# Two-layer transformer trunk with attention, dense feed-forward and routed experts

A Trainium2 kernel in raw Bass, and a series of changes to it. Each change is traced through the code, then its result is given.

The kernel runs two attention layers, a dense feed-forward block and eight routed experts on 256 tokens, with one instruction stream per engine and hand-written semaphores. The sync queue streams weight units of 2048 columns into slots of `raw`; the scalar engine copies each unit into `whi` (counted by `hi_rdy`), the vector engine forms the remainder in `wlo` (`lo_rdy`), and the tensor engine multiplies with both and counts `w_used`. Both `whi` and `wlo` hold three units, so the scalar engine refills a unit only after the `w_used` count of its last use. In attention, scores go to PSUM banks 0 to 3, the vector engine adds the bias and takes maxima, and the scalar engine exponentiates. For each expert the kernel gathers tokens with a one-hot matmul, runs 42 weight units, and scatters the result back into `acc`.

## The inputs

The reference program's inputs, by name, type and shape:

~~~text
x: float32 [1, 256, 1024]
e_w_in: float32 [1, 1024, 2312]
e_b_forget: float32 [1, 8]
e_sinks: float32 [1, 8]
e_w_out: float32 [1, 1024, 1024]
e_ln1_g: float32 [1, 1024]
e_ln1_b: float32 [1, 1024]
e_w_gate: float32 [1, 1024, 2816]
e_w_up: float32 [1, 1024, 2816]
e_w_down: float32 [1, 2816, 1024]
e_ln2_g: float32 [1, 1024]
e_ln2_b: float32 [1, 1024]
o_w_in: float32 [1, 1024, 3072]
o_lambda_q1: float32 [1, 64]
o_lambda_k1: float32 [1, 64]
o_lambda_q2: float32 [1, 64]
o_lambda_k2: float32 [1, 64]
o_subln_g: float32 [1, 128]
o_w_out: float32 [1, 1024, 1024]
o_ln1_g: float32 [1, 1024]
o_ln1_b: float32 [1, 1024]
o_w_router: float32 [1, 1024, 8]
o_w_gate: float32 [1, 8, 1024, 3584]
o_w_up: float32 [1, 8, 1024, 3584]
o_w_down: float32 [1, 8, 3584, 1024]
o_ln2_g: float32 [1, 1024]
o_ln2_b: float32 [1, 1024]
~~~

## The kernel

This version passes the check below. Parts that the changes do not touch are left out, as marked.

~~~python
from contextlib import ExitStack
import numpy as np
import concourse.bass as bass
from concourse import mybir
ALU = mybir.AluOpType
ACT = mybir.ActivationFunctionType
AX_X = mybir.AxisListType.X
F32 = mybir.dt.float32
F32R = mybir.dt.float32r
I32 = mybir.dt.int32
P = 128
D = 1024
TOK = 256
TB = TOK // P
KT = D // P
CHUNK = 64
DH = 64
HEADS = 8
A_Q, A_KV, B_W = 512, 128, 512
D_FF = 2816
N_EXP = 8
D_FFE = 3584
ALPHA = 4.0 ** 0.25
EPS = 1e-5
LAMBDA_INIT = 0.8 - 0.6 * float(np.exp(-0.3))
BIG = 3.0e38
UNIT = 2048
FC = D_FF // 256
EC = D_FFE // 512
U_IN_E, U_OUT, U_FFN, U_IN_O = 10, 4, 3 * FC, 12
K_OUT_E = U_IN_E
K_FFN = K_OUT_E + U_OUT
K_IN_O = K_FFN + U_FFN
K_OUT_O = K_IN_O + U_IN_O
N_DENSE = K_OUT_O + U_OUT
PER_EXP = 6 * EC
SPLIT_AHEAD = 3
N_MOE = N_EXP * PER_EXP
N_PASS0 = N_MOE + SPLIT_AHEAD
DENSE_SLOTS = 7
SLOTS = 14
assert N_DENSE % DENSE_SLOTS == 0 and PER_EXP % SLOTS == 0
assert N_DENSE % SPLIT_AHEAD == 0 and PER_EXP % SPLIT_AHEAD == 0
FFN_ORDER = []
# ... lines 45 to 47 left out
EXP_ORDER = []
# ... lines 49 to 53 left out
C_ID, C_TRI, C_QS, C_IOTA, C_REV, C_END = 0, 128, 384, 388, 516, 524
BIAS_W = 384
B_A, B_B, B_C, B_END = 0, 384, 768, 1152
GROUPS = [("A", 0, 0), ("A", 1, 0), ("B", 0, 0), ("B", 1, 0),
          ("C", 0, 0), ("C", 0, 1), ("C", 1, 0), ("C", 1, 1)]
TR_BEFORE = [0]
for _g in GROUPS:
    TR_BEFORE.append(TR_BEFORE[-1] + 2 * (_g[1] + 1))
def slope(h):
    return 2.0 ** (-(h + 1))
def dense_slot(k):
    if k < N_DENSE:
        return k % DENSE_SLOTS, k // DENSE_SLOTS + 1
    return moe_slot(k - N_DENSE)
def moe_slot(m):
    s = (m + DENSE_SLOTS) % SLOTS
    return s, (N_DENSE // DENSE_SLOTS if s < DENSE_SLOTS else 0) + m // SLOTS + 1
def trunk(nc, x_in, w_dense, w_moe, cst, bias_cst, vec_rows, sinks, b_forget, lam_rows, subln, w_router, out):
    with ExitStack() as ctx:
        def sb(name, shape, dt=F32):
            return ctx.enter_context(nc.sbuf_tensor(name, shape, dt))
        def sem(name):
            return ctx.enter_context(nc.semaphore(name))
        raw = sb("raw", [P, SLOTS * UNIT])
        whi = sb("whi", [P, SPLIT_AHEAD, UNIT], F32R)
        wlo = sb("wlo", [P, SPLIT_AHEAD, UNIT], F32R)
        x = sb("x", [P, TB, D])
        acc = sb("acc", [P, TB, D])
        xth = sb("xth", [P, KT, TOK], F32R)
        xtl = sb("xtl", [P, KT, TOK], F32R)
        hth = sb("hth", [P, 512], F32R)
        htl = sb("htl", [P, 512], F32R)
# ... lines 86 to 88 left out
        wrh = sb("wrh", [P, KT, N_EXP], F32R)
        wrl = sb("wrl", [P, KT, N_EXP], F32R)
        mx = sb("mx", [P, 2, 8])
        negm = sb("negm", [P, 2, 8])
        sm = sb("sm", [P, 2, 8])
        den = sb("den", [P, 2, 8])
        rec = sb("rec", [P, 2, 8])
        snk = sb("snk", [P, 3, 8])
        logf = sb("logf", [P, TB, 8])
        stats = sb("stats", [P, TB, 2, 6])
        mv = sb("mv", [P, TB, 2])
        var = sb("var", [P, 2, 8])
        std = sb("std", [P, 2, 8])
        eps = sb("eps", [P, 1])
        lam = sb("lam", [P, 4])
        posm = sb("posm", [P, TB, 17])
        gates = sb("gates", [P, TB, 17])
        flag = sb("flag", [1, 1], I32)
        extra = raw[:, DENSE_SLOTS * UNIT:]
        qa = extra[:, 0:1024].rearrange("p (b t) -> p b t", t=TOK)
        ka = extra[:, 1024:1536].rearrange("p (b t) -> p b t", t=TOK)
        qb = extra[:, 1536:2560].rearrange("p (b t) -> p b t", t=TOK)
        kb = extra[:, 2560:3584].rearrange("p (b t) -> p b t", t=TOK)
        ve = extra[:, 3584:4864].rearrange("p (t n) -> p t n", t=TB)
        cumt = extra[:, 4864:5120]
        ncumt = extra[:, 5120:5376]
        fz = extra[:, 5376:5520].rearrange("p (i n) -> p i n", n=16)
        qo = extra[:, 0:2048].rearrange("p (b t) -> p b t", t=TOK)
        ko = extra[:, 2048:4096].rearrange("p (b t) -> p b t", t=TOK)
        vo = extra[:, 4096:6144].rearrange("p (t n) -> p t n", t=TB)
        S = [extra[:, 6144 + 2048 * i:8192 + 2048 * i].rearrange("p (h n) -> p h n", h=8) for i in range(2)]
        PT = [extra[:, 10240 + 2048 * i:12288 + 2048 * i].rearrange("p (k n) -> p k n", k=2) for i in range(2)]
        gb_extra = extra[:, 12288:14336].rearrange("p (i n) -> p i n", i=2)
        gb_last = raw[:, 0:2048].rearrange("p (i n) -> p i n", i=2)
        bias = work[:, 0:B_END]
        wr_raw = work[:, B_END:B_END + 64].rearrange("p (k n) -> p k n", n=8)
        sub_g = work[:, B_END + 64:B_END + 192]
        lam_in = work[:, B_END + 192:B_END + 384].rearrange("p (i n) -> p i n", n=DH)
        lam_in2 = sb("lam_in2", [P, DH])
        y = work[:, 0:1024]
        ohot = work[:, 1024:1280].rearrange("p (t s) -> p t s", t=TB)
        ohot_t = work[:, 1280:1536]
        rt = [htmp[:, 16 * i:16 * i + 16].rearrange("p (t n) -> p t n", t=TB) for i in range(16)]
        r1 = [htmp[:, 256 + 2 * i:258 + 2 * i] for i in range(8)]
        ident = con[:, C_ID:C_ID + 128]
        tri = con[:, C_TRI:C_TRI + 128]
        ones = con[:, C_TRI + 128:C_TRI + 256]
        iota = con[:, C_IOTA:C_IOTA + 128]
        revidx = con[:, C_REV:C_REV + 8]
        ps = [ctx.enter_context(nc.psum_tensor(f"ps{i}", [P, 512], F32)) for i in range(8)]
        loaded = [sem(f"loaded{i}") for i in range(SLOTS)]
        c_in = sem("consts_in")
        x_in_s = sem("x_in")
# ... lines 142 to 150 left out
        in_ev = sem("proj_evacuated")
        s_ps = sem("scores_in_psum")
        s_max = sem("scores_biased")
        neg_rdy = sem("negmax_ready")
# ... lines 155 to 161 left out
        fg_s = sem("forget_scalar")
        cum_ps = sem("cum_in_psum")
        cum_rdy = sem("cum_ready")
        lam_v = sem("lambda_sums")
        lam_s = sem("lambda_exps")
# ... lines 167 to 181 left out
        m_ps = sem("expert_gate_up_in_psum")
        m_silu = sem("expert_silu")
        m_h = sem("expert_hidden")
        m_tr = sem("expert_hidden_t_in_psum")
        m_hi = sem("expert_hidden_hi")
        m_lo = sem("expert_hidden_lo")
        ga_ps = sem("gathered_in_psum")
        ga_hi = sem("gathered_hi")
        ga_lo = sem("gathered_lo")
        oh_rdy = sem("onehot_ready")
        oht_ps = sem("onehot_t_in_psum")
        oht_rdy = sem("onehot_t_ready")
        ye_rdy = sem("expert_out_ready")
        sc_ps = sem("scattered_in_psum")
        sc_acc = sem("scattered_added")
        dve_self = sem("vector_chain")
        act_self = sem("scalar_chain")
        stored = sem("stored")
        SCORE_ORDER = (0, 2, 1, 3, 4, 6, 5, 7)
        def score_at(h):
            return ps[2 * (h % 2) + h // 4], (h // 2 % 2) * 256
        def unit(t, j):
            return t[:, j % SPLIT_AHEAD, :]
        def as_cols(t, j):
            return unit(t, j).rearrange("p (k n) -> p k n", k=KT)
        def as_rows(t, j):
            return unit(t, j).rearrange("p (k n) -> p k n", k=2)
        def as_half(t, j):
            return unit(t, j).rearrange("p (k n) -> p k n", k=4)
        def yb(tb, n):
            return ps[4 + 2 * tb + n]
        block = ctx.enter_context(nc.Block())
        @block.sync
        def _(sp):
            def load(src, s):
                sp.dma_start(raw[:, s * UNIT:(s + 1) * UNIT], src).then_inc(loaded[s], 16)
            sp.dma_start(x[:, :, :], x_in.rearrange("a (t p) d -> p (a t) d", p=P)).then_inc(x_in_s, 16)
            for k in range(N_DENSE):
                if k >= DENSE_SLOTS:
                    sp.wait_ge(lo_rdy, k - DENSE_SLOTS + 1)
                load(w_dense[k], dense_slot(k)[0])
            for m in range(SLOTS):
                if m < DENSE_SLOTS - 1:
                    sp.wait_ge(o_ev, 8)
                elif m == DENSE_SLOTS - 1:
                    sp.wait_ge(src_rdy, 8)
                else:
                    sp.wait_ge(lo_rdy, N_DENSE + m - 2 * DENSE_SLOTS + 1)
                load(w_moe[m], moe_slot(m)[0])
            with sp.Fori(0, N_EXP - 1) as e:
                for j in range(PER_EXP):
                    sp.wait_ge(lo_rdy, e * PER_EXP + (N_DENSE + j + 1))
                    load(w_moe[e * PER_EXP + (SLOTS + j)], moe_slot(SLOTS + j)[0])
            for m in range(SLOTS + (N_EXP - 1) * PER_EXP, N_PASS0):
                sp.wait_ge(lo_rdy, N_DENSE + m - SLOTS + 1)
                load(w_moe[m], moe_slot(m)[0])
            sp.wait_ge(flag_rdy, 1)
            more = sp.value_load(flag[0:1, 0:1], min_val=0, max_val=1)
            with sp.If(more > 0):
                with sp.Fori(N_EXP, 2 * N_EXP) as e:
                    for j in range(PER_EXP):
                        m0 = SPLIT_AHEAD + j
                        sp.wait_ge(lo_rdy, e * PER_EXP + (N_DENSE + m0 - SLOTS + 1))
                        load(w_moe[(e - N_EXP) * PER_EXP + m0], moe_slot(m0)[0])
            with sp.Else():
                sp.nop()
# ... lines 248 to 252 left out
        def _(pool):
# ... lines 254 to 266 left out
            with pool.If(more > 0):
                pool.wait_ge(lo_rdy, N_DENSE + N_MOE + N_PASS0)
            with pool.Else():
                pool.wait_ge(lo_rdy, N_DENSE + N_PASS0)
            pool.dma_start(gb_last, vec_rows[3].partition_broadcast(P)).then_inc(gb_in, 16)
        @block.tensor
        def _(pe):
            mm = pe.matmul
            def three(o, lh, ll, rh, rl, start, stop):
                mm(o, lh, rh, start=start, stop=False)
                mm(o, lh, rl, start=False, stop=False)
                return mm(o, ll, rh, start=False, stop=stop)
            def turn(t, banks=(0, 1, 2, 3)):
                src = acc if t in (1, 4) else x
                for tb in range(TB):
# ... lines 282 to 288 left out
                    for half in range(2):
                        for i in range(4):
                            kt = 4 * half + i
                            r = pe.transpose(ps[banks[2 * tb + half]][:, i * P:(i + 1) * P],
                                             src[:, tb, kt * P:(kt + 1) * P], ident)
                        r.then_inc(xt_ps, 1)
                pe.wait_ge(xth_rdy, 4 * (t + 1))
                pe.wait_ge(xtl_rdy, 4 * (t + 1))
            def to_rows(k, bank):
                h, l = as_cols(whi, k), as_cols(wlo, k)
                for b in range(2):
                    for kt in range(KT):
                        c = slice(b * P, b * P + P)
                        r = three(ps[bank][:, b * TOK:(b + 1) * TOK], h[:, kt, c], l[:, kt, c],
                                  xth[:, kt, :], xtl[:, kt, :], kt == 0, kt == KT - 1)
                return r
            def to_cols(k, bank, n):
                h, l = as_cols(whi, k), as_cols(wlo, k)
                for tb in range(TB):
                    for kt in range(KT):
                        t = slice(tb * P, tb * P + P)
                        r = three(ps[bank][:, tb * 256:tb * 256 + n], xth[:, kt, t], xtl[:, kt, t],
                                  h[:, kt, 0:n], l[:, kt, 0:n], kt == 0, kt == KT - 1)
                return r
            def project(k0, n_t, widths):
                for i in range(n_t + len(widths)):
                    k = k0 + i
                    seen = (k - k0) + (0 if k0 == 0 else U_IN_E)
                    if i >= 4:
                        pe.wait_ge(in_ev, seen - 3)
                    pe.wait_ge(lo_rdy, k + 1)
                    if i < n_t:
                        r = to_rows(k, 4 + i % 4)
                    else:
                        r = to_cols(k, 4 + i % 4, widths[i - n_t])
                    r.then_inc(w_used, 1)
            def attention(layer):
                gs = range(4 * layer, 4 * layer + 4)
                pe.wait_ge(in_ev, U_IN_E if layer == 0 else U_IN_E + U_IN_O)
                def scores(g):
                    kind, qblk, mp = GROUPS[g]
                    nk = P * (qblk + 1)
                    q_cols = slice(qblk * P, qblk * P + P)
                    if g % 4:
                        pe.wait_ge(s_max, 8 * g)
                    if kind == "B" and qblk == 0:
                        cumulate()
                    for h in SCORE_ORDER:
                        rows = slice(64 * (h % 2), 64 * (h % 2) + 64)
                        if kind == "A":
                            q, kk = qa[rows, h // 2, q_cols], ka[rows, int(h // 4 != h % 2), 0:nk]
                        elif kind == "B":
                            q, kk = qb[rows, h // 2, q_cols], kb[rows, h // 2, 0:nk]
                        else:
                            b = 4 * mp + h // 2
                            q, kk = qo[rows, b, q_cols], ko[rows, b, 0:nk]
                        bank, c0 = score_at(h)
                        o = bank[:, c0:c0 + nk]
                        r = mm(o, q, kk, start=True, stop=kind != "B")
                        if kind == "B":
                            r0 = 64 * (h % 2)
                            pick = ident[r0:r0 + 8, r0 + h:r0 + h + 1]
                            mm(o, pick.to_broadcast([8, P]), ncumt[r0:r0 + 8, 0:nk], start=False, stop=False)
                            r = mm(o, cumt[r0:r0 + 8, q_cols], pick.to_broadcast([8, nk]), start=False, stop=True)
                        if h & 2:
                            r.then_inc(s_ps, 1)
                def cumulate():
                    pe.wait_ge(fg_v, 4)
                    for r0 in (0, 64):
                        mm(ps[7][r0:r0 + 8, 0:P], logf[:, 0, :], tri, start=True, stop=True)
                        mm(ps[7][r0:r0 + 8, P:TOK], logf[:, 0, :], ones, start=True, stop=False)
                        r = mm(ps[7][r0:r0 + 8, P:TOK], logf[:, 1, :], tri, start=False, stop=True)
                    r.then_inc(cum_ps, 1)
                    pe.wait_ge(cum_rdy, 1)
                def turn_probs(g):
                    n = TR_BEFORE[g]
                    for kt in range(GROUPS[g][1] + 1):
                        for half in range(2):
                            if n >= 2:
                                pe.wait_ge(pt_ev, n - 1)
                            pe.wait_ge(e_rdy, 8 * g + 4 * half + 4)
                            for i in range(4):
                                r = pe.transpose(ps[4 + half][:, i * P:(i + 1) * P],
                                                 S[g % 2][:, 4 * half + i, kt * P:(kt + 1) * P], ident)
                            r.then_inc(tr_ps, 1)
                            n += 1
                def values(g):
                    kind, qblk, _ = GROUPS[g]
                    pe.wait_ge(pt_ev, TR_BEFORE[g + 1])
                    if g >= 2:
                        pe.wait_ge(o_ev, g if kind == "C" else g - 1)
                    for h in range(8):
# ... lines 381 to 384 left out
                        for kt in range(qblk + 1):
# ... lines 386 to 389 left out
                            else:
                                v = vo[:, kt, h * P:(h + 1) * P]
                            r = mm(o, PT[g % 2][:, kt, h * P:(h + 1) * P], v, start=kt == 0, stop=kt == qblk)
                    r.then_inc(o_ps, 1)
                scores(gs[0])
# ... lines 395 to 399 left out
            def mix_rows(k, i, n_rows, lh, ll):
                h, l = as_rows(whi, k), as_rows(wlo, k)
                for r2 in range(2):
                    for tb in range(TB):
                        for n in range(2):
                            c = slice(n * 512, n * 512 + 512)
                            r = three(yb(tb, n)[:, :], lh(r2, tb), ll(r2, tb), h[:, r2, c], l[:, r2, c],
                                      i == 0 and r2 == 0, i == n_rows - 1 and r2 == 1)
                r.then_inc(w_used, 1)
            def out_proj(k0):
                for i in range(U_OUT):
                    pe.wait_ge(lo_rdy, k0 + i + 1)
                    mix_rows(k0 + i, i, U_OUT,
                             lambda r2, tb: xth[:, 2 * i + r2, tb * P:(tb + 1) * P],
                             lambda r2, tb: xtl[:, 2 * i + r2, tb * P:(tb + 1) * P])
# ... lines 415 to 452 left out
            mm(ps[1][0:1, 16:24], ones[:, 0:1], chosen[:, 0, :], start=True, stop=False)
            mm(ps[1][0:1, 16:24], ones[:, 0:1], chosen[:, 1, :], start=False, stop=True).then_inc(pos_ps, 1)
            def gather(n):
                pe.wait_ge(oh_rdy, n + 1)
                for kt in range(KT):
                    bank = ps[1 if kt < 4 else 3]
                    for tb in range(TB):
                        r = mm(bank[:, (kt % 4) * P:(kt % 4) * P + P], x[:, tb, kt * P:(kt + 1) * P],
                               ohot[:, tb, :], start=tb == 0, stop=tb == TB - 1)
                r.then_inc(ga_ps, 1)
            def scatter(n):
                pe.wait_ge(ye_rdy, n + 1)
                pe.wait_ge(oht_rdy, n + 1)
                for i in range(4):
                    tb, nn = divmod(i, 2)
                    if i >= 2:
                        pe.wait_ge(sc_acc, n * 4 + (i - 1))
                    mm(ps[7 if i % 2 == 0 else 4][:, :], ohot_t[:, tb * P:(tb + 1) * P],
                       y[:, nn * 512:(nn + 1) * 512], start=True, stop=True).then_inc(sc_ps, 1)
            def expert(e):
                def hidden_t(c):
                    pe.wait_ge(m_h, e * EC + (c + 1))
                    if c == 0:
                        pe.wait_ge(sc_acc, e * 4 + 4)
                    for i in range(4):
                        r = pe.transpose(ps[4][:, i * P:(i + 1) * P], htmp[:, i * P:(i + 1) * P], ident)
                    r.then_inc(m_tr, 1)
                for j, (what, c, half) in enumerate(EXP_ORDER):
                    if j == 0:
                        pe.wait_ge(ga_lo, e + 1)
                    pe.wait_ge(lo_rdy, e * PER_EXP + (N_DENSE + j + 1))
                    if what == "down":
                        if half == 0:
                            pe.wait_ge(m_lo, e * EC + (c + 1))
                        h, l = as_rows(whi, j), as_rows(wlo, j)
                        for r2 in range(2):
                            f = slice((2 * half + r2) * P, (2 * half + r2 + 1) * P)
                            for n in range(2):
                                cc = slice(n * 512, n * 512 + 512)
                                r = three(ps[5 + n][:, :], hth[:, f], htl[:, f], h[:, r2, cc], l[:, r2, cc],
                                          c == 0 and half == 0 and r2 == 0,
                                          c == EC - 1 and half == 1 and r2 == 1)
                    else:
                        bank = ps[(0 if what == "gate" else 2) + c % 2]
                        h, l = as_half(whi, j), as_half(wlo, j)
                        for i in range(4):
                            kt = 4 * half + i
                            r = three(bank[:, :], xth[:, kt, 0:P], xtl[:, kt, 0:P], h[:, i, :], l[:, i, :],
                                      kt == 0, kt == KT - 1)
                    r.then_inc(w_used, 1)
                    if j == 3:
                        scatter(e)
                        pe.wait_ge(sc_acc, e * 4 + 3)
                        for tb in range(TB):
                            r = pe.transpose(ps[7][:, tb * P:(tb + 1) * P], ohot[:, tb, :], ident)
                        r.then_inc(oht_ps, 1)
                    if (what, half) == ("gate", 1) and c:
                        hidden_t(c - 1)
                    if j == PER_EXP - 5:
                        gather(e + 1)
                    if j == PER_EXP - 3:
                        hidden_t(EC - 1)
# ... lines 515 to 526 left out
        def _(act):
            A = act.activation
            def hi(wait, used, j, slot):
                act.wait_ge(loaded[slot], wait)
                if used is not None:
                    act.wait_ge(w_used, used)
                A(unit(whi, j), raw[:, slot * UNIT:(slot + 1) * UNIT], ACT.Copy).then_inc(hi_rdy, 1)
            def split(k):
                s, n = dense_slot(k)
                hi(16 * n, k - SPLIT_AHEAD + 1 if k >= SPLIT_AHEAD else None, k, s)
            def turned(t, banks=(0, 1, 2, 3)):
                for i in range(4):
                    tb, half = divmod(i, 2)
                    act.wait_ge(xt_ps, 4 * t + i + 1)
                    A(xth[:, 4 * half:4 * half + 4, tb * P:(tb + 1) * P],
                      ps[banks[i]][:, :].rearrange("p (k n) -> p k n", k=4), ACT.Copy).then_inc(xth_rdy, 1)
            def root(n, i, w, scale=1.0):
                act.wait_ge(var_rdy, n + 1)
                A(std[:, i, 0:w], var[:, i, 0:w], ACT.Sqrt, bias=eps[:, 0:1], scale=scale).then_inc(std_rdy, 1)
            def exps(g):
                act.wait_ge(neg_rdy, g + 1)
                nk = P * (GROUPS[g][1] + 1)
                for h in range(8):
                    A(S[g % 2][:, h, 0:nk], S[g % 2][:, h, 0:nk], ACT.Exp, bias=negm[:, g % 2, h:h + 1],
                      accum_out=sm[:, g % 2, h:h + 1]).then_inc(e_rdy, 1)
                if GROUPS[g][0] == "A":
                    A(den[:, g % 2, :], den[:, g % 2, :], ACT.Exp).then_inc(snk_exp, 1)
            def attention(layer):
                gs = range(4 * layer, 4 * layer + 4)
                exps(gs[0])
                for g in gs:
                    n = TR_BEFORE[g]
                    if g >= 2:
                        act.wait_ge(o_ps, g - 1)
                    for kt in range(GROUPS[g][1] + 1):
                        for half in range(2):
                            act.wait_ge(tr_ps, n + 1)
                            A(PT[g % 2][:, kt, half * 512:(half + 1) * 512], ps[4 + half][:, :],
                              ACT.Copy).then_inc(pt_ev, 1)
                            n += 1
                    if g == 0:
                        act.wait_ge(cum_ps, 1)
                        for r0 in (0, 64):
                            A(cumt[r0:r0 + 8, :], ps[7][r0:r0 + 8, 0:TOK], ACT.Copy)
                            r = A(ncumt[r0:r0 + 8, :], ps[7][r0:r0 + 8, 0:TOK], ACT.Copy, scale=-1.0)
                        r.then_inc(cum_rdy, 1)
                    if g + 1 in gs:
                        exps(g + 1)
                    if g in (5, 7):
                        root(4 + (g - 5) // 2, (g - 5) // 2, 8, 1.0 / P)
            def evac_even(i):
                b = ps[4 + i % 4][:, :].rearrange("p (b t) -> p b t", b=2)
                act.wait_ge(w_used, i + 1)
                if i < 2:
                    for s in range(2):
                        r = A(qa[:, 2 * i + s, :], b[:, s, :], ACT.Copy, scale=con[:, C_QS + 2 * i + s:C_QS + 2 * i + s + 1])
                elif i == 2:
                    r = A(ka[:, :, :], b, ACT.Copy)
                elif i < 5:
                    r = A(qb[:, 2 * (i - 3):2 * (i - 3) + 2, :], b, ACT.Copy, scale=DH ** -0.5)
                elif i < 7:
                    r = A(kb[:, 2 * (i - 5):2 * (i - 5) + 2, :], b, ACT.Copy)
                elif i < 9:
                    r = A(ve[:, :, (i - 7) * 256:(i - 6) * 256], b, ACT.Copy)
                else:
                    A(ve[:, :, B_W:B_W + A_KV], b[:, :, 0:A_KV], ACT.Copy)
                    r = A(fz[:, 0, :].rearrange("p (t n) -> p t n", t=TB), b[:, :, A_KV:A_KV + 8], ACT.Copy)
                r.then_inc(in_ev, 1)
            def evac_odd(i):
                b = ps[4 + i % 4][:, :].rearrange("p (b t) -> p b t", b=2)
                act.wait_ge(w_used, K_IN_O + i + 1)
                if i < 4:
                    for s in range(2):
                        blk = 2 * i + s
                        r = A(qo[:, blk, :], b[:, s, :], ACT.Copy, scale=con[:, C_QS + blk % 4:C_QS + blk % 4 + 1])
                elif i < 8:
                    r = A(ko[:, 2 * (i - 4):2 * (i - 4) + 2, :], b, ACT.Copy)
                else:
                    r = A(vo[:, :, (i - 8) * 256:(i - 7) * 256], b, ACT.Copy)
                r.then_inc(in_ev, 1)
            act.wait_ge(c_in, 16)
# ... lines 608 to 611 left out
            act.wait_ge(small_in, 7 * 16)
            A(wrh[:, :, :], wr_raw, ACT.Copy).then_inc(wr_h, 1)
            act.wait_ge(lam_v, 1)
            A(lam[:, 0:2], lam[:, 0:2], ACT.Exp).then_inc(lam_s, 1)
            for k in range(N_DENSE):
# ... lines 617 to 619 left out
                if k == U_IN_E - 1:
                    act.wait_ge(fg_v, 1)
                    A(fz[:, 2, :], fz[:, 2, :], ACT.Exp, scale=-1.0).then_inc(fg_s, 1)
                    act.wait_ge(fg_v, 2)
                    A(fz[:, 4, :], fz[:, 3, :], ACT.Ln).then_inc(fg_s, 1)
# ... lines 625 to 630 left out
                if K_FFN <= k < K_IN_O:
                    what, c = FFN_ORDER[k - K_FFN]
                    if what == "up":
                        act.wait_ge(w_used, k + 1)
                        if c:
                            act.wait_ge(f_lo, c)
                        A(htmp[:, :], ps[c % 2][:, :], ACT.Silu).then_inc(f_silu, 1)
                        if c == 0:
                            act.wait_ge(f_h, 1)
                            A(hth[:, :], htmp[:, :], ACT.Copy).then_inc(f_hi, 1)
                    if what == "down" and c < FC - 1:
                        act.wait_ge(w_used, k + 1)
                        act.wait_ge(f_h, c + 2)
                        A(hth[:, :], htmp[:, :], ACT.Copy).then_inc(f_hi, 1)
                if k == K_IN_O - 1:
                    root(2, 0, 1)
# ... lines 647 to 651 left out
                    attention(1)
                    turned(4)
            root(6, 0, 1)
            root(7, 1, 1)
            turned(5)
            act.wait_ge(top_v, 1)
            A(r1[3], r1[2], ACT.Exp).then_inc(top_s, 1)
            act.wait_ge(flag_rdy, 1)
            A(y, iota.unsqueeze(1).to_broadcast([P, 8, P]), ACT.Copy, scale=0.0).then_inc(ye_rdy, 1)
            A(ohot_t, con[:, 0:256], ACT.Copy, scale=0.0).then_inc(oht_rdy, 1)
            def gathered(n):
                for q in range(2):
                    act.wait_ge(ga_ps, n + 1)
                    r = A(xth[:, 4 * q:4 * q + 4, 0:P], ps[1 + 2 * q][:, :].rearrange("p (k n) -> p k n", k=4), ACT.Copy)
                r.then_inc(ga_hi, 1)
            def expert(e):
                for j, (what, c, half) in enumerate(EXP_ORDER):
                    s, n = moe_slot(j + SPLIT_AHEAD)
                    hi(e * (16 * (PER_EXP // SLOTS)) + 16 * n, e * PER_EXP + (N_DENSE + j + 1), j, s)
                    if j == 4:
                        act.wait_ge(oht_ps, e + 1)
                        A(ohot_t, ps[7][:, 0:256], ACT.Copy).then_inc(oht_rdy, 1)
                    if (what, half) == ("up", 1):
                        act.wait_ge(w_used, e * PER_EXP + (N_DENSE + j + 1))
                        A(htmp[:, :], ps[c % 2][:, :], ACT.Silu).then_inc(m_silu, 1)
                    if ((what, half) == ("gate", 1) and c) or j == PER_EXP - 3:
                        act.wait_ge(m_tr, e * EC + (c if j != PER_EXP - 3 else EC))
                        A(hth[:, :], ps[4][:, :], ACT.Copy).then_inc(m_hi, 1)
                    if j == PER_EXP - 4:
                        gathered(e + 1)
                    if j == PER_EXP - 1:
                        act.wait_ge(w_used, e * PER_EXP + (N_DENSE + j + 1))
                        for nn in range(2):
                            r = A(y[:, nn * 512:(nn + 1) * 512], ps[5 + nn][:, :], ACT.Copy)
                        r.then_inc(ye_rdy, 1)
            gathered(0)
            with act.Fori(0, N_EXP) as e:
                expert(e)
            more = act.value_load(flag[0:1, 0:1], min_val=0, max_val=1)
            with act.If(more > 0):
                with act.Fori(N_EXP, 2 * N_EXP) as e:
                    expert(e)
            with act.Else():
                act.nop()
            root(8, 0, 1)
            root(9, 1, 1)
        @block.vector
        def _(dve):
            chained = [0]
            def link(r):
                chained[0] += 1
                r.then_inc(dve_self, 1)
                dve.wait_ge(dve_self, chained[0])
            def lo(count, j, slot):
                dve.wait_ge(hi_rdy, count)
                dve.tensor_tensor(unit(wlo, j), raw[:, slot * UNIT:(slot + 1) * UNIT],
                                  unit(whi, j).bitcast(F32), ALU.subtract).then_inc(lo_rdy, 1)
            def split(k):
                lo(k + 1, k, dense_slot(k)[0])
            def turned(t, banks=(0, 1, 2, 3)):
                for i in range(4):
                    tb, half = divmod(i, 2)
                    part = (slice(None), slice(4 * half, 4 * half + 4), slice(tb * P, (tb + 1) * P))
                    dve.wait_ge(xth_rdy, 4 * t + i + 1)
                    dve.tensor_tensor(xtl[part], ps[banks[i]][:, :].rearrange("p (k n) -> p k n", k=4),
                                      xth[part].bitcast(F32), ALU.subtract).then_inc(xtl_rdy, 1)
            def score_max(g):
                kind, qblk, _ = GROUPS[g]
                nk = P * (qblk + 1)
                b0 = {"A": B_A, "B": B_B, "C": B_C}[kind] + P * qblk
                if g % 4 >= 2:
                    dve.wait_ge(tr_ps, TR_BEFORE[g - 1])
                for i, h in enumerate(SCORE_ORDER):
                    dve.wait_ge(s_ps, 4 * g + i // 2 + 1)
                    bank, c0 = score_at(h)
                    dve.tensor_tensor_reduce(
                        out=S[g % 2][:, h, 0:nk], in0=bank[:, c0:c0 + nk],
                        in1=bias[:, b0:b0 + nk], scale=1.0 if kind == "B" else slope(h), scalar=-BIG,
                        op0=ALU.add, op1=ALU.max, accum_out=mx[:, g % 2, h:h + 1]).then_inc(s_max, 1)
                dve.wait_ge(s_max, 8 * g + 8)
                if kind == "A":
                    link(dve.scalar_tensor_tensor(out=negm[:, g % 2, :], in0=mx[:, g % 2, :], scalar=-1.0,
                                                  in1=snk[:, 1, :], op0=ALU.mult, op1=ALU.min))
                    dve.tensor_tensor(den[:, g % 2, :], snk[:, 0, :], negm[:, g % 2, :], ALU.add).then_inc(neg_rdy, 1)
                else:
                    dve.tensor_scalar(negm[:, g % 2, :], mx[:, g % 2, :], -1.0, None, ALU.mult).then_inc(neg_rdy, 1)
            def head_out(g):
                kind, qblk, mp = GROUPS[g]
                r8 = rec[:, g % 2, :]
                dve.wait_ge(e_rdy, 8 * g + 8)
                if kind == "A":
                    dve.wait_ge(snk_exp, g + 1)
                    link(dve.tensor_tensor(sm[:, g % 2, :], sm[:, g % 2, :], den[:, g % 2, :], ALU.add))
                link(dve.reciprocal(r8, sm[:, g % 2, :]))
                if kind == "C" and mp == 1:
                    link(dve.tensor_scalar(r8, r8, lam[:, 3:4], None, ALU.mult))
                dve.wait_ge(o_ps, g + 1)
                if kind != "C":
                    o = acc[:, qblk, (0 if kind == "A" else 512):(512 if kind == "A" else 1024)]
                    r = dve.tensor_tensor(o.rearrange("p (h n) -> p h n", h=8),
                                          ps[6 + g % 2][:, :].rearrange("p (h n) -> p h n", h=8),
                                          r8.unsqueeze(2).to_broadcast([P, 8, DH]), ALU.mult)
                    r.then_inc(o_ev, 1)
                    return
                for half in range(2):
                    o = acc[:, qblk, half * 512:(half + 1) * 512].rearrange("p (h n) -> p h n", h=4)
                    p4 = ps[6 + half][:, :].rearrange("p (h n) -> p h n", h=4)
                    rb = r8[:, 4 * half:4 * half + 4].unsqueeze(2).to_broadcast([P, 4, P])
                    if mp == 0:
                        r = dve.tensor_tensor(o, p4, rb, ALU.mult)
# ... lines 762 to 771 left out
            def head_norm(qblk):
                for half in range(2):
                    o = acc[:, qblk, half * 512:(half + 1) * 512]
                    link(dve.tensor_tensor(htmp[:, :], o, o, ALU.mult))
                    r = dve.reduce_sum(var[:, qblk, 4 * half:4 * half + 4],
                                       htmp[:, :].rearrange("p (h n) -> p h n", h=4), axis=AX_X)
                    if half == 0:
                        link(r)
                r.then_inc(var_rdy, 1)
            def head_norm_end(qblk):
                dve.wait_ge(std_rdy, 5 + qblk)
                link(dve.reciprocal(std[:, qblk, :], std[:, qblk, :]))
                o = acc[:, qblk, :].rearrange("p (h n) -> p h n", h=8)
                link(dve.tensor_tensor(o, o, std[:, qblk, :].unsqueeze(2).to_broadcast([P, 8, P]), ALU.mult))
                dve.tensor_tensor(o, o, sub_g.unsqueeze(1).to_broadcast([P, 8, P]), ALU.mult).then_inc(src_rdy, 1)
            def attention(layer):
                gs = range(4 * layer, 4 * layer + 4)
                score_max(gs[0])
                for g in gs:
                    if g + 1 in gs:
                        score_max(g + 1)
                    head_out(g)
                    if g in (5, 7):
                        head_norm((g - 5) // 2)
                        head_norm_end((g - 5) // 2)
# ... lines 797 to 880 left out
            def over(a):
                return a.unsqueeze(2).to_broadcast([P, TB, 8])
            def pick_top(src, m, k1, oh):
                link(dve.tensor_reduce(m, src, AX_X, ALU.max))
                link(dve.tensor_tensor(eq, src, over(m), ALU.is_equal))
                link(dve.tensor_tensor(cand, eq, rev_b, ALU.mult))
                link(dve.tensor_reduce(k1, cand, AX_X, ALU.max))
                link(dve.tensor_tensor(oh, cand, over(k1), ALU.is_equal))
# ... lines 889 to 910 left out
            link(dve.tensor_scalar(r1[4][0:1, 0:1], r1[4][0:1, 0:1], float(P), None, ALU.is_gt))
            dve.tensor_copy(flag[:, :], r1[4][0:1, 0:1]).then_inc(flag_rdy, 1)
            link(dve.tensor_scalar(acc[:, :, :], x[:, :, :], ALPHA, None, ALU.mult))
            def one_hot(n, e):
                for tb in range(TB):
                    r = dve.tensor_scalar(ohot[:, tb, :], iota, posm[:, tb, bass.ds(e, 1)], None, ALU.is_equal)
                r.then_inc(oh_rdy, 1)
            def gathered(n):
                dve.wait_ge(ga_hi, n + 1)
                for q in range(2):
                    part = (slice(None), slice(4 * q, 4 * q + 4), slice(0, P))
                    r = dve.tensor_tensor(xtl[part], ps[1 + 2 * q][:, :].rearrange("p (k n) -> p k n", k=4),
                                          xth[part].bitcast(F32), ALU.subtract)
                r.then_inc(ga_lo, 1)
            def scattered(n):
                for i in range(4):
                    tb, nn = divmod(i, 2)
                    o = acc[:, tb, nn * 512:(nn + 1) * 512]
                    dve.wait_ge(sc_ps, n * 4 + (i + 1))
                    dve.scalar_tensor_tensor(out=o, in0=ps[7 if i % 2 == 0 else 4][:, :],
                                             scalar=gates[:, tb, bass.ds(n, 1)], in1=o,
                                             op0=ALU.mult, op1=ALU.add).then_inc(sc_acc, 1)
            def expert(e):
                for j, (what, c, half) in enumerate(EXP_ORDER):
                    lo(e * PER_EXP + (N_DENSE + j + SPLIT_AHEAD + 1), j, moe_slot(j + SPLIT_AHEAD)[0])
                    if (what, half) == ("up", 1):
                        dve.wait_ge(m_silu, e * EC + (c + 1))
                        dve.tensor_tensor(htmp[:, :], htmp[:, :], ps[2 + c % 2][:, :], ALU.mult).then_inc(m_h, 1)
                    if j == 3:
                        scattered(e)
                    if j == 4:
                        dve.wait_ge(oht_ps, e + 1)
                        one_hot(e + 1, e + 1)
                    if ((what, half) == ("gate", 1) and c) or j == PER_EXP - 3:
                        dve.wait_ge(m_hi, e * EC + (c if j != PER_EXP - 3 else EC))
                        dve.tensor_tensor(htl[:, :], ps[4][:, :], hth[:, :].bitcast(F32), ALU.subtract).then_inc(m_lo, 1)
                    if j == PER_EXP - 4:
                        gathered(e + 1)
# ... lines 949 to 982 left out
def col_units(w):
    n = w.shape[1] // 256
    return w.reshape(KT, P, n, 256).transpose(2, 1, 0, 3).reshape(n, P, UNIT)
def row_units(w):
    n = w.shape[0] // 256
    return w.reshape(n, 2, P, D).transpose(0, 2, 1, 3).reshape(n, P, UNIT)
# ... lines 989 to 1014 left out
def kernel(**inputs):
# ... lines 1016 to 1036 left out
    args = [nc.dram_tensor(k, v.shape, mybir.dt.from_np(v.dtype), kind="ExternalInput").ap()
            for k, v in arrays.items()]
    out = nc.dram_tensor("out", (1, TOK, D), F32, kind="ExternalOutput").ap()
# ... lines 1040 to 1043 left out
~~~

## The check

Each version is built for the chip and then run in the instruction-level simulator with its race detector on. The run must end, and the outputs must be finite and agree with the reference within bounds. A version can fail by a data race (a PSUM bank conflict among them), a semaphore race, a deadlock, NaN or inf, wrong values, a read of memory that it has not written, or a refusal by the build. The simulator fills memory that was never written with NaN and refuses most reads of bytes that still belong to an earlier tile.

## Change 1, to the kernel above

~~~diff
--- before.py
+++ after.py
@@ -350,8 +350,7 @@
                             pick = ident[r0:r0 + 8, r0 + h:r0 + h + 1]
                             mm(o, pick.to_broadcast([8, P]), ncumt[r0:r0 + 8, 0:nk], start=False, stop=False)
                             r = mm(o, cumt[r0:r0 + 8, q_cols], pick.to_broadcast([8, nk]), start=False, stop=True)
-                        if h & 2:
-                            r.then_inc(s_ps, 1)
+                        r.then_inc(s_ps, 1)
                 def cumulate():
                     pe.wait_ge(fg_v, 4)
                     for r0 in (0, 64):
~~~

The change makes the tensor engine increment s_ps after every head in scores, where before only heads with h & 2 set did so. Two things are to be checked: whether s_ps at 4 * g + i // 2 + 1 in score_max implies that head h of group g is complete in PSUM, and whether the tensor engine never writes a score bank while score_max reads it.

`SCORE_ORDER` begins 0, 2, 1, 3, and `score_at` places heads 0 and 2 in `ps[0]`, at columns 0 and 256. `score_max` waits for `4 * g + i // 2 + 1`, so in group 0 it asks for count 1 before reading either head. With `r.then_inc(s_ps, 1)` after every head, count 1 means only that head 0 is complete; head 2 makes count 2. For i = 1 the awaited count no longer covers its head.

After head 0 the tensor engine goes on to head 2, which writes `ps[0]` from column 256, with no wait between. At count 1 the vector engine starts its read of head 0 from columns 0 to 127 of `ps[0]`. The only line for the opposite direction, `pe.wait_ge(s_max, 8 * g)`, stands before a whole group and is skipped for g = 0.

The Trainium skill's PSUM page states that a TensorE write and a VectorE read in one bank and quadrant collide even at disjoint columns. This read at i = 0 precedes the unfinished head at i = 1, so the bank conflict is met first, and a chip would be harmed too.

Verdict: it fails with a data race.

Result: the version failed with a data race.

~~~text
PsumBankConflict: PSUM bank conflict (core 0): DVE READ(ps0) and the earlier PE WRITE(ps0) both use PSUM bank 0, partitions 0-31, and nothing orders them: the earlier instruction is PE instruction #498 and engine DVE is only synchronized with PE instructions through #497. Two engines may not access one 2048-byte PSUM bank within the same 32-partition quadrant at the same time, reads included and whether or not their bytes overlap (here partitions 0-127 on PE and 0-127 on DVE): the bank is one single-ported RAM per partition and the hardware does not arbitrate. On trn2 the NEFF runs to completion and NRT reports TRAINIUM_NC_ERROR_TYPE_PSUM_COLLISION (NRT_EXEC_COMPLETED_WITH_ERR, code 1004), a colliding read can return corrupted data and a colliding Activation or DVE write is mostly dropped; measured for every pairing of a PE write, an Activation read or write and a DVE read or write in one block, clean across quadrants and across banks. Order the two with a semaphore wait, or put them on different banks. (neuron-cc's scheduler fences such pairs, in a pass concourse does not run; Tile serializes the accesses to each PSUM bank.)
[cut]
~~~

## Change 2, to the kernel above

~~~diff
--- before.py
+++ after.py
@@ -333,7 +333,7 @@
                         pe.wait_ge(s_max, 8 * g)
                     if kind == "B" and qblk == 0:
                         cumulate()
-                    for h in SCORE_ORDER:
+                    for h in range(8):
                         rows = slice(64 * (h % 2), 64 * (h % 2) + 64)
                         if kind == "A":
                             q, kk = qa[rows, h // 2, q_cols], ka[rows, int(h // 4 != h % 2), 0:nk]
~~~

The change makes scores issue the heads in the order 0 to 7, while score_max still reads them in SCORE_ORDER and s_ps is still incremented at heads with h & 2 set. Two things are to be checked: whether each s_ps count that score_max awaits covers both heads of its bank, and whether neighbouring matmuls on rows 0 and 64 write different banks.

In the new order the heads with `h & 2` set are 2, 3, 6 and 7, so these make counts 1 to 4 of a group. `score_max` takes heads 0 and 2 at count 1, heads 1 and 3 at count 2, heads 4 and 6 at count 3, heads 5 and 7 at count 4. Head 2 is issued after 0, 3 after 1, 6 after 4 and 7 after 5, and the Trainium skill's TensorE page has MATMULs completing in program order. By `score_at` these pairs fill `ps[0]`, `ps[2]`, `ps[1]` and `ps[3]`, so each count covers its whole bank and no later head of the group writes it. The total stays four, which keeps `4 * g` right.

The rows follow h % 2, and the bank is `2 * (h % 2) + h // 4`. Rows from 0 write only `ps[0]` and `ps[1]`, rows from 64 only `ps[2]` and `ps[3]`. The sequence of banks is 0, 2, 0, 2, 1, 3, 1, 3, so neighbours differ. In kind B the two added matmuls start at `r0 = 64 * (h % 2)`, the same rows as their head.

Verdict: it passes the check.

Result: the version passed the check.

## Change 3, on top of change 2

~~~diff
--- before.py
+++ after.py
@@ -110,8 +110,8 @@
         qb = extra[:, 1536:2560].rearrange("p (b t) -> p b t", t=TOK)
         kb = extra[:, 2560:3584].rearrange("p (b t) -> p b t", t=TOK)
         ve = extra[:, 3584:4864].rearrange("p (t n) -> p t n", t=TB)
-        cumt = extra[:, 4864:5120]
-        ncumt = extra[:, 5120:5376]
+        cumt = extra[0:8, 4864:5120]
+        ncumt = extra[0:8, 5120:5376]
         fz = extra[:, 5376:5520].rearrange("p (i n) -> p i n", n=16)
         qo = extra[:, 0:2048].rearrange("p (b t) -> p b t", t=TOK)
         ko = extra[:, 2048:4096].rearrange("p (b t) -> p b t", t=TOK)
@@ -197,9 +197,6 @@
         dve_self = sem("vector_chain")
         act_self = sem("scalar_chain")
         stored = sem("stored")
-        SCORE_ORDER = (0, 2, 1, 3, 4, 6, 5, 7)
-        def score_at(h):
-            return ps[2 * (h % 2) + h // 4], (h // 2 % 2) * 256
         def unit(t, j):
             return t[:, j % SPLIT_AHEAD, :]
         def as_cols(t, j):
@@ -342,23 +339,18 @@
                         else:
                             b = 4 * mp + h // 2
                             q, kk = qo[rows, b, q_cols], ko[rows, b, 0:nk]
-                        bank, c0 = score_at(h)
-                        o = bank[:, c0:c0 + nk]
+                        o = ps[h // 2][:, (h % 2) * 256:(h % 2) * 256 + nk]
                         r = mm(o, q, kk, start=True, stop=kind != "B")
                         if kind == "B":
-                            r0 = 64 * (h % 2)
-                            pick = ident[r0:r0 + 8, r0 + h:r0 + h + 1]
-                            mm(o, pick.to_broadcast([8, P]), ncumt[r0:r0 + 8, 0:nk], start=False, stop=False)
-                            r = mm(o, cumt[r0:r0 + 8, q_cols], pick.to_broadcast([8, nk]), start=False, stop=True)
-                        if h & 2:
-                            r.then_inc(s_ps, 1)
+                            pick = ident[0:8, h:h + 1]
+                            mm(o, pick.to_broadcast([8, P]), ncumt[:, 0:nk], start=False, stop=False)
+                            r = mm(o, cumt[:, q_cols], pick.to_broadcast([8, nk]), start=False, stop=True)
+                        r.then_inc(s_ps, 1)
                 def cumulate():
                     pe.wait_ge(fg_v, 4)
-                    for r0 in (0, 64):
-                        mm(ps[7][r0:r0 + 8, 0:P], logf[:, 0, :], tri, start=True, stop=True)
-                        mm(ps[7][r0:r0 + 8, P:TOK], logf[:, 0, :], ones, start=True, stop=False)
-                        r = mm(ps[7][r0:r0 + 8, P:TOK], logf[:, 1, :], tri, start=False, stop=True)
-                    r.then_inc(cum_ps, 1)
+                    mm(ps[7][0:8, 0:P], logf[:, 0, :], tri, start=True, stop=True)
+                    mm(ps[7][0:8, P:TOK], logf[:, 0, :], ones, start=True, stop=False)
+                    mm(ps[7][0:8, P:TOK], logf[:, 1, :], tri, start=False, stop=True).then_inc(cum_ps, 1)
                     pe.wait_ge(cum_rdy, 1)
                 def turn_probs(g):
                     n = TR_BEFORE[g]
@@ -566,10 +558,8 @@
                             n += 1
                     if g == 0:
                         act.wait_ge(cum_ps, 1)
-                        for r0 in (0, 64):
-                            A(cumt[r0:r0 + 8, :], ps[7][r0:r0 + 8, 0:TOK], ACT.Copy)
-                            r = A(ncumt[r0:r0 + 8, :], ps[7][r0:r0 + 8, 0:TOK], ACT.Copy, scale=-1.0)
-                        r.then_inc(cum_rdy, 1)
+                        A(cumt, ps[7][0:8, 0:TOK], ACT.Copy)
+                        A(ncumt, ps[7][0:8, 0:TOK], ACT.Copy, scale=-1.0).then_inc(cum_rdy, 1)
                     if g + 1 in gs:
                         exps(g + 1)
                     if g in (5, 7):
@@ -721,11 +711,10 @@
                 b0 = {"A": B_A, "B": B_B, "C": B_C}[kind] + P * qblk
                 if g % 4 >= 2:
                     dve.wait_ge(tr_ps, TR_BEFORE[g - 1])
-                for i, h in enumerate(SCORE_ORDER):
-                    dve.wait_ge(s_ps, 4 * g + i // 2 + 1)
-                    bank, c0 = score_at(h)
+                for h in range(8):
+                    dve.wait_ge(s_ps, 8 * g + h + 1)
                     dve.tensor_tensor_reduce(
-                        out=S[g % 2][:, h, 0:nk], in0=bank[:, c0:c0 + nk],
+                        out=S[g % 2][:, h, 0:nk], in0=ps[h // 2][:, (h % 2) * 256:(h % 2) * 256 + nk],
                         in1=bias[:, b0:b0 + nk], scale=1.0 if kind == "B" else slope(h), scalar=-BIG,
                         op0=ALU.add, op1=ALU.max, accum_out=mx[:, g % 2, h:h + 1]).then_inc(s_max, 1)
                 dve.wait_ge(s_max, 8 * g + 8)
~~~

The change places heads 2i and 2i + 1 in bank ps[i], signals s_ps per head, and keeps one copy of cumt and ncumt on partitions 0 to 7. Two things are to be checked: whether matmuls reading rows from 0 and from 64 never write one bank at once, and whether score_max never reads a bank that scores is still writing.

`rows` is `slice(64 * (h % 2), 64 * (h % 2) + 64)`, so head 0 contracts over partitions 0 to 63 and head 1 over 64 to 127. The new output is `ps[h // 2][:, (h % 2) * 256:(h % 2) * 256 + nk]`: both heads write `ps[0]`, at columns 0 and 256, on all 128 output partitions. The two matmuls stand next to each other in group 0, and no wait lies between them.

Different row tiles of one tiling mode run concurrently in the array. The Trainium skill's PSUM page says that two TensorE writes from different row tiles of one tiling mode into one bank and quadrant raise a collision, and that software has to order them. The version it starts from kept even heads in `ps[0]` and `ps[1]` and odd heads in `ps[2]` and `ps[3]`; here nothing orders head 1 against head 0.

At the second place, `dve.wait_ge(s_ps, 8 * g + h + 1)` releases the read of head 0 while head 1 still writes `ps[0]`, a second conflict. It needs head 0 complete and counted, whereas head 1 follows head 0 directly, so the conflict between the two matmuls is met first.

Verdict: it fails with a data race.

Result: the version failed with a data race.

~~~text
PsumBankConflict: PSUM bank conflict (core 0): PE WRITE(ps0) and the earlier PE WRITE(ps0) both use PSUM bank 0, partitions 0-31, and nothing orders them: the earlier instruction is PE instruction #497 and engine PE is only synchronized with PE instructions through #496. PSUM collision: two Tensor Engine matmuls from different row tiles (stationary operands at SBUF partitions 0 and 64, tiling mode 64x128) write the same PSUM bank quadrant (partitions 0-127 and 0-127) without ordering. The PE array runs different row tiles of one tiling mode concurrently; on trn2 this is NRT error 1004 (PSUM_COLLISION) at 4 or more fp32 columns per matmul and silently wrong sums at 1-2 columns. Order the two with a semaphore wait, or put them on different banks. (neuron-cc's scheduler fences such pairs, in a pass concourse does not run; Tile serializes the accesses to each PSUM bank.)
[cut]
~~~

## Change 4, to the kernel above

~~~diff
--- before.py
+++ after.py
@@ -667,8 +667,9 @@
             def expert(e):
                 for j, (what, c, half) in enumerate(EXP_ORDER):
                     s, n = moe_slot(j + SPLIT_AHEAD)
-                    hi(e * (16 * (PER_EXP // SLOTS)) + 16 * n, e * PER_EXP + (N_DENSE + j + 1), j, s)
-                    if j == 4:
+                    if j != PER_EXP - 3:
+                        hi(e * (16 * (PER_EXP // SLOTS)) + 16 * n, e * PER_EXP + (N_DENSE + j + 1), j, s)
+                    if j == 6:
                         act.wait_ge(oht_ps, e + 1)
                         A(ohot_t, ps[7][:, 0:256], ACT.Copy).then_inc(oht_rdy, 1)
                     if (what, half) == ("up", 1):
~~~

In the scalar engine's expert loop, the change leaves out the call of hi at j == PER_EXP - 3 and moves the copy of ps[7] into ohot_t from j == 4 to j == 6. Two things are to be checked: whether every lo still finds its whi unit written and its hi_rdy count reached, and whether ps[7] stays unchanged until the copy to ohot_t has read it.

The vector engine's `lo` awaits `hi_rdy` at `e * PER_EXP + (N_DENSE + j + SPLIT_AHEAD + 1)`. With `N_DENSE` 63 and `PER_EXP` 42, that is 106 at j == 39 of e = 0. The 66 counts before the loop and one for each j from 0 to 38 make 105; at j == 39 the scalar engine now copies no unit. Its next `hi`, at j == 40, waits for `w_used` 104, which needs unit 40 on the tensor engine.

Units 40 and 41 are the down halves of chunk 6, since `hidden_t(EC - 1)` follows unit 39. Unit 40 therefore waits for `m_lo` 7. The vector engine gives that count at j == 39, in the lines after the `lo` that stands waiting for 106. The scalar engine waits on the tensor engine, the tensor engine on the vector engine, and the vector engine on the scalar engine: a deadlock.

The other place holds. After the transposes at j == 3, the next writer of `ps[7]` is `scatter(e + 1)`, which awaits `oht_rdy` e + 2. One count precedes the loop, so the copy at j == 6 makes that count.

Verdict: it deadlocks.

Result: the version deadlocked.

~~~text
DeadlockException: Deadlock detected!
simulate(): machine quiescent with 32 timeline(s) still parked — deadlock:
  core 0 I-1175: parked on SemWait { wait: SyncWait { sync_type: semaphore, id: 119, ant_name: Some("lo_ready"), wait_mode: sem_ge_imm, wait_value: Some(402), wait_reg: None }, receive_overhead_ns: 8 }
  core 0 I-5130: parked on DeviceAcquire { device: Engine { engine: PE, component: WAIT_STAGE }, role: OTHER, parts: DeviceParts { mask: 65535, mode: 0 } }
  core 0 I-5130: parked on SemWait { wait: SyncWait { sync_type: semaphore, id: 161, ant_name: Some("expert_hidden_lo"), wait_mode: sem_ge_reg, wait_value: None, wait_reg: Some("PE_tmp_5119") }, receive_overhead_ns: 29 }
  core 0 I-5131: parked on DeviceAcquire { device: Engine { engine: PE, component: WAIT_STAGE }, role: OTHER, parts: DeviceParts { mask: 65535, mode: 0 } }
[cut]
~~~
